# A change to a kernel

A Trainium2 kernel in Tile. Each change is traced through the code before it is run; then its result is given, and at the end why.

## The inputs

From the reference program:

~~~python
D_MODEL = 1024
BATCH = 1
SEQ = 256
DEPTH = 2
HEAD_DIM = 64
A_HEADS = 6
A_WIDTH = A_HEADS * HEAD_DIM
B_Q_HEADS = 6
B_KV_HEADS = 2
B_WIDTH = B_Q_HEADS * HEAD_DIM
B_KV_WIDTH = B_KV_HEADS * HEAD_DIM
C_HEADS = 4
C_WIDTH = C_HEADS * HEAD_DIM
D_MIX = A_WIDTH + B_WIDTH + C_WIDTH
IN_SPLITS = (3 * A_WIDTH, A_WIDTH, 2 * A_HEADS, 2 * A_HEADS,
             B_WIDTH, B_KV_WIDTH, B_KV_WIDTH,
             2 * C_WIDTH, C_WIDTH, C_WIDTH, C_WIDTH)
D_IN = sum(IN_SPLITS)
CONV_K = 5
GDN_CHUNK = 64
HGRN_CHUNK = 64
Q_BLOCK = 128
GRID_W = 64
ROPE_AXIS_DIM = HEAD_DIM // 2
ROPE_THETA = 10000.0
MEM_TOKENS = 256
X_HEADS = 4
X_HEAD_DIM = D_MODEL // X_HEADS
D_FF = 2816
N_EXPERTS = 8
TOP_K = 2
D_FF_EXPERT = 3584
MOE_BLOCK = 128
N_DENSE = (DEPTH + 1) // 2
N_MOE = DEPTH // 2
DN_ALPHA = (2 * DEPTH) ** 0.25
DN_BETA = (8 * DEPTH) ** -0.25
LN_EPS = 1e-5
RMS_EPS = 1e-6
kernel_name = 'hybrid_parallel_heads_deepnorm_encoder'
~~~

The reference program's inputs, by name, type and shape:

~~~text
x: float32 [1, 256, 1024]
mem: float32 [1, 256, 1024]
w_in: float32 [2, 1024, 3480]
conv_w: float32 [2, 5, 1152]
gdn_a_log: float32 [2, 2, 6]
gdn_dt_bias: float32 [2, 2, 6]
gdn_norm_w: float32 [2, 64]
q_norm_w: float32 [2, 64]
k_norm_w: float32 [2, 64]
hgrn_lb_logits: float32 [2, 256]
hgrn_norm_w: float32 [2, 64]
w_out: float32 [2, 1024, 1024]
ln1_g: float32 [2, 1024]
ln1_b: float32 [2, 1024]
xq: float32 [2, 1024, 1024]
xk: float32 [2, 1024, 1024]
xv: float32 [2, 1024, 1024]
xo: float32 [2, 1024, 1024]
ln2_g: float32 [2, 1024]
ln2_b: float32 [2, 1024]
ffn_wg: float32 [1, 1024, 2816]
ffn_wu: float32 [1, 1024, 2816]
ffn_wd: float32 [1, 2816, 1024]
moe_router: float32 [1, 1024, 8]
moe_wg: float32 [1, 8, 1024, 3584]
moe_wu: float32 [1, 8, 1024, 3584]
moe_wd: float32 [1, 8, 3584, 1024]
ln3_g: float32 [2, 1024]
ln3_b: float32 [2, 1024]
~~~

## The kernel

This version passes the check below. Parts that the changes do not touch are left out, as marked.

~~~python
import math
from contextlib import ExitStack, contextmanager
import numpy as np
import concourse.bass as bass
import concourse.tile as tile
from concourse import mybir
from concourse._compat import with_exitstack
F32 = mybir.dt.float32
F32R = mybir.dt.float32r
I32 = mybir.dt.int32
U32 = mybir.dt.uint32
AF = mybir.ActivationFunctionType
OP = mybir.AluOpType
AX = mybir.AxisListType
PSUM = bass.MemoryType.PSUM
P = 128
D = 1024
KT = D // P
S = 256
NH = S // P
L = 2
HD = 64
AH, AW = 6, 384
CH, CW = 4, 256
D_IN = 3480
D_FF = 2816
NE = 8
FE = 3584
XH = 4
ALPHA = (2 * L) ** 0.25
# ... lines 31 to 50 left out
XB = 2
# ... lines 52 to 57 left out
def _constants():
# ... lines 59 to 62 left out
    parts = {}
# ... lines 64 to 70 left out
    parts["iotas"] = np.tile(p[None, :], (P, 1))
    e = np.arange(NE)
    parts["lower"] = np.tile((e[None, :] < e[:, None])[None], (P, 1, 1))
# ... lines 74 to 102 left out
    st = np.stack([-sin, sin], 2).reshape(NH, P, 64).transpose(1, 0, 2)
    parts["cos"], parts["sin"] = ct, st
    for k in ("strict", "incl", "tri", "blk64", "pm", "cos", "sin", "hm", "strict32"):
        parts[k] = parts.pop(k)
    cols, where = [], {}
    at = 0
# ... lines 109 to 114 left out
def _tiles():
# ... lines 116 to 119 left out
    def down(i, n):
        return [(i, k, 2, 0, D) for k in range(0, n // P, 2)]
# ... lines 122 to 140 left out
    for name, tiles in _tiles().items():
        at = 0
# ... lines 143 to 147 left out
def tile_encoder(ctx: ExitStack, tc: tile.TileContext, a: dict, out: bass.AP, cw: dict):
    nc = tc.nc
    V, A, G, T, SY = nc.vector, nc.scalar, nc.gpsimd, nc.tensor, nc.sync
# ... lines 151 to 153 left out
    psa = ctx.enter_context(tc.tile_pool(name="psa", bufs=3, space=PSUM))
    psf = ctx.enter_context(tc.tile_pool(name="psf", bufs=1, space=PSUM))
    psb = ctx.enter_context(tc.tile_pool(name="psb", bufs=4, space=PSUM))
    A.preload_act_table_set("natural_log_exp_and_others")
    def bank(pool, tag, name, dt=F32):
        return pool.tile([P, 512], dt, name=name, tag=tag)
# ... lines 160 to 167 left out
    raws, parts, halves, last_load = [], [], [], []
    in_mixer, layer = [False], [0]
    def rotate(ring):
        ring.append(ring.pop(0))
        return ring[-1]
    @contextmanager
    def weights(name, bufs=2, side="left", ring=parts):
        with tc.tile_pool(name="W" + name, bufs=bufs, side=side, reuse_waits="tile") as pool:
# ... lines 176 to 180 left out
    cmx = cst.enter_context(tc.tile_pool(name="cmx", bufs=1, reuse_waits="tile"))
# ... lines 182 to 192 left out
    before = small("before")
# ... lines 194 to 211 left out
    rows = cmx.tile([P, L, 280], F32, name="rows")
# ... lines 213 to 253 left out
    def in_turn(i):
        e = i.ins.engine
        if e in pinned:
            tc.add_manual_dep(i.ins, pinned[e].ins.name, mybir.DependencyInfo(
                mybir.DependencyClass.NoSync, mybir.DependencyReason.DATA), reason="in_turn")
        pinned[e] = i
    def wload(name, i, k0, n0, c0, n1, late=(), whole=None):
        n = n0 * n1
        W = rotate(parts)
        raw = rotate(raws).tile([P, 2048], F32, name="wr")
        at = where[name, i, k0, n0, c0, n1]
# ... lines 265 to 268 left out
        if not late and gate[0] <= 0 < gate[0] + GATED:
            late = ln_end
# ... lines 271 to 295 left out
        raw = rotate(raws).tile([P, 2048], F32, name="wr")
        at = where[name, i, k0, n0, c0, n1]
# ... lines 298 to 309 left out
        for _ in steps:
# ... lines 311 to 313 left out
        live = list(range(len(parts)))
# ... lines 315 to 363 left out
        for hf in range(NH):
# ... lines 365 to 367 left out
    def rms_rstd(dst, ss, n, bias=None):
        A.activation(dst, ss, AF.Ln, bias=eps_b, scale=1.0 / n)
        A.activation(dst, dst, AF.Exp, scale=-0.5, bias=z_b if bias is None else bias)
# ... lines 371 to 382 left out
        A.activation(dst, src, AF.Exp, scale=-1.0)
        A.activation(dst, dst, AF.Ln, bias=1.0)
    def sigm(dst, src):
        log_sig(dst, src)
        A.activation(dst, dst, AF.Exp, scale=-1.0)
    def mixer(l, xh, xl, kctx):
        wi = ("w_in", l)
        with tc.tile_pool(name=f"mx{l}", bufs=1, reuse_waits="tile") as M, ExitStack() as mctx:
            M1 = mctx.enter_context(tc.tile_pool(name=f"mw{l}", bufs=1, reuse_waits="tile"))
            g2 = slots(M, "g2", 512, 4)
            g_ = slots(M, "a15", AW, A15)
            big = slots(M1, "big", 3 * (S + 4), XB)
# ... lines 395 to 571 left out
            def A2(k_t, v_t, beta, ef, cdp, fb, AT, U64, col_b):
# ... lines 573 to 637 left out
                for hf in range(NH):
                    po = bank(psa, "pa", "ps_o")[:, :AW].rearrange("p (h i) -> p h i", h=AH)
# ... lines 640 to 646 left out
                    first = True
                    for d in range(2):
# ... lines 649 to 651 left out
                        for e in range(2):
# ... lines 653 to 660 left out
                            V.tensor_mul(tq[rr, e::2], pq[rr],
                                         ef[rr, hf, 0, d * 6 + e:d * 6 + 6:2, None].to_broadcast([rr.stop - rr.start, 3, 64]))
                        if len(cs) == 2:
                            V.tensor_add(oa, po if first else oa, tq)
                        else:
                            rest = slice(64 - cs[0] * 64, 128 - cs[0] * 64)
                            if first:
                                V.tensor_copy(oa[rest], po[rest])
                            V.tensor_add(oa[rr], po[rr] if first else oa[rr], tq[rr])
                        first = False
# ... lines 671 to 676 left out
            zs = [g_("zs", (AH, HD)) for _ in range(NH)]
            bd = M.tile([P, NH, 24], F32, name="bd")
            def ev_z(hf, ps):
# ... lines 680 to 682 left out
                G.tensor_mul(zs[hf], zs[hf], rows[:, l, None, 24:88].to_broadcast([P, AH, HD]))
            def heads(f0):
                return proj_feat_steps(*wi, f0 * P, AW, xh, xl, lambda f, ps: ev_conv(f0 + f, ps))
# ... lines 686 to 691 left out
            pb = bank(psb, "pb", "ps_bd")
            for k in range(KT):
                T.matmul(pb[0:24, :S], wh[:, k], xh[:, k], start=k == 0, stop=False)
                T.matmul(pb[0:24, :S], wh[:, k], xl[:, k], start=False, stop=False)
                T.matmul(pb[0:24, :S], wl[:, k], xh[:, k], start=False, stop=k == KT - 1)
            bdT = g2("bdT", (S,))
            A.activation(bdT[0:24], pb[0:24, :S], AF.Copy)
            pb = bank(psb, "pb", "ps_bt")[:, :NH * 24].rearrange("p (h c) -> p h c", h=NH)
            for hf in range(NH):
                T.transpose(pb[:, hf], bdT[0:24, hf * P:hf * P + P], ident[0:24, 0:24])
            A.activation(bd, pb, AF.Copy)
# ... lines 703 to 708 left out
            sg = [c2("sg", (2, CW)) for _ in range(NH)]
            qc = c2("qc", (2, S))
            def ev_q(f, ps):
                sgm = g2("sgm", (S,))
                sigm(sgm, ps)
                V.scalar_tensor_tensor(qc[:, f], sgm, 0.125, ps, op0=OP.mult, op1=OP.mult)
# ... lines 715 to 727 left out
            qk = [M.tile([P, 8, HD], F32, name="qk", bufs=2) for _ in range(NH)]
            wst.close()
            hst = mctx.enter_context(ExitStack())
            halves.append(hst.enter_context(tc.tile_pool(name=f"wh{l}", bufs=2, side="right", reuse_waits="tile")))
            M2 = mctx.enter_context(tc.tile_pool(name=f"my{l}", bufs=1, reuse_waits="tile"))
            oc = [M.tile([P, 3, S], F32, name="oc", tag="kvs", bufs=2).rearrange("p f t -> p (f t)")[:, :CW]
                  .rearrange("p (h d) -> p h d", h=CH) for _ in range(NH)]
            def fill():
                yield from proj_tok_steps(*wi, 3 * AW, AW, xh, xl, ev_z, (qbank, fbank))
                yield from proj_tok_steps(
# ... lines 738 to 740 left out
            run(mixer_c(l, M, big, c2, g2, M2, sg, qc, ci, cg, oc))
            a2 += (A1c(*a1[3:]), col_b)
            raws.remove(KX)
            kx = KX.tile([P, 2048], F32, name="wr").rearrange("p (k t) -> p k t", k=KT)
# ... lines 745 to 752 left out
            ME = (wst if l == L - 1 else kctx).enter_context(
                tc.tile_pool(name=f"me{l}", bufs=1, side="right", reuse_waits="tile"))
# ... lines 755 to 757 left out
            vx = kv.tile([P, NH, D], F32, name="vx")
            def more():
                for i in ks:
                    yield (i - KF) / (1.25 - KF)
                for i in memory_v(l, 0, *mem, vx):
                    yield (1 - KF + i / 4) / (1.25 - KF)
# ... lines 764 to 766 left out
    def memory(parts):
        mr = rotate(raws).tile([P, 2048], F32, name="wr").rearrange("p (k t) -> p k t", k=KT)
        SY.dma_start(mr, a["memT"].rearrange("(k p) t -> p k t", p=P))
        for k0 in (0, 4):
            evac_split(*(t[:, k0:k0 + 4] for t in (*parts, mr)))
        return parts
    def memory_k(l, memh, meml, kx):
        n = 0
        for _ in proj_feat_steps("xk", l, 0, D, memh, meml, lambda f, ps: A.activation(kx[:, f], ps, AF.Copy), fbank):
            n += 1
            yield n / 64
    def memory_v(l, c, memh, meml, vx, banks=None):
        n = 0
        for _ in proj_tok_steps("xv", l, c * 512, 512, memh, meml,
                                lambda hf, ps: A.activation(vx[:, hf, c * 512:c * 512 + 512], ps, AF.Copy), banks):
            n += 1
            yield n / 16
    def head_norm(M, o, nh, gate, tag):
# ... lines 785 to 787 left out
        V.tensor_reduce(ss[:, 0], sq, axis=AX.X, op=OP.add)
        rms_rstd(ss[:, 1], ss[:, 0], HD)
        V.tensor_mul(o, o, ss[:, 1, :, None].to_broadcast([P, nh, HD]))
        V.tensor_mul(o, o, gate)
    def softmax_rows(M, ps, n, scale, pt):
        st = M.tile([P, 3, n], F32, name="sm", bufs=3)
        V.tensor_reduce(st[:, 0], ps, axis=AX.X, op=OP.max)
        V.tensor_scalar(st[:, 0], st[:, 0], -scale, None, op0=OP.mult)
        for i in range(n):
            A.activation(pt[:, i], ps[:, i], AF.Exp, scale=scale, bias=st[:, 0, i:i + 1], accum_out=st[:, 1, i:i + 1])
        V.reciprocal(st[:, 2], st[:, 1])
        for i in range(n):
            V.tensor_scalar(pt[:, i], pt[:, i], st[:, 2, i:i + 1], None, op0=OP.mult)
    def mixer_b(l, M, g_, qk, vb, mh, ml):
        qkT = [M.tile([P, 2, S], F32, name="qkT", bufs=2) for _ in range(2)]
        for hf in range(NH):
# ... lines 804 to 807 left out
            V.tensor_reduce(ss[:, 0], rt, axis=AX.X, op=OP.add)
            rms_rstd(ss[:, 1], ss[:, 0], HD)
            V.tensor_mul(q, q, ss[:, 1, :, None].to_broadcast([P, 8, HD]))
            G.tensor_mul(q[:, 0:6], q[:, 0:6], rows[:, l, None, 88:152].to_broadcast([P, 6, HD]))
            G.tensor_mul(q[:, 6:8], q[:, 6:8], rows[:, l, None, 152:216].to_broadcast([P, 2, HD]))
# ... lines 813 to 815 left out
            for a_ in range(2):
                for b in range(2):
                    V.tensor_mul(sw[:, :, a_, b], qv[:, :, a_, 1 - b], sv[:, a_, b, None, :].to_broadcast([P, 8, 16]))
            G.tensor_mul(q, q, cost[:, hf, None, :].to_broadcast([P, 8, HD]))
# ... lines 820 to 824 left out
            ps = bank(psb, "pb", "ps_qT").rearrange("p (f t) -> p f t", f=4)
# ... lines 826 to 829 left out
        for t in range(3):
            for e in range(2):
# ... lines 832 to 834 left out
                ps = bank(psb, "pb", "ps_sc").rearrange("p (h k) -> p h k", h=2)
                for hf in range(NH):
                    T.matmul(ps[:, hf], qkT[t // 2][r, t % 2, hf * P:hf * P + P], qkT[1][r, 1, :], start=True, stop=True)
                yield (e + 2 * t + 0.33) / 6
                pt = g_("pt", (2, S))
                softmax_rows(M, ps, 2, 0.125, pt)
                pp = bank(psb, "pb", "ps_PT").rearrange("p (k q) -> p k q", k=2)
# ... lines 842 to 845 left out
                yield (e + 2 * t + 0.67) / 6
                po = bank(psb, "pb", "ps_ob")
                oe = slice((h % 2) * 64, (h % 2) * 64 + 64)
                for k in range(2):
                    T.matmul(po[oe, :S], vb[:, k, e, :], PT[:, k, :], start=k == 0, stop=k == 1)
                evac_split(mh[oe, 3 + h // 2, :], ml[oe, 3 + h // 2, :], po[oe, :S])
                yield (e + 2 * t + 1) / 6
    def mixer_c(l, MS, big, c2, g2, M, sg, qc, ci, cg, oc):
# ... lines 854 to 856 left out
        for hf in range(NH):
            sl = g_("sl", (2, CW))
            A.activation(sl, sg[hf], AF.Exp, scale=-1.0)
            if l > 0:
                V.tensor_mul(sl, sl, lb[:, 1, None, :].to_broadcast([P, 2, CW]))
                V.tensor_add(sl, sl, lb[:, 0, None, :].to_broadcast([P, 2, CW]))
                A.activation(sg[hf], sl, AF.Ln)
            sign = 1.0 if l > 0 else -1.0
            kf.append(g_("kf", (2, CW)))
            V.tensor_scalar(kf[hf], sl, -1.0, 1.0, op0=OP.mult, op1=OP.add)
            lfh.append(M.tile([P, 2, CW], F32R, name="lfh", bufs=2))
            lfl.append(M.tile([P, 2, CW], F32R, name="lfl", bufs=2))
            A.activation(lfh[hf], sg[hf], AF.Copy, scale=sign)
            V.scalar_tensor_tensor(lfl[hf], sg[hf], sign, R_(lfh[hf]), op0=OP.mult, op1=OP.subtract)
        kT = [c2("kT", (2, S)) for _ in range(2)]
        for hf in range(NH):
            ps = bank(psb, "pb", "ps_kT").rearrange("p (d h t) -> p d h t", d=2, h=2)
# ... lines 874 to 880 left out
        cd = [M.tile([P, 2, 8], F32, name="cd", bufs=2) for _ in range(2)]
        qd = []
        for hf in range(NH):
            tok = slice(hf * P, hf * P + P)
            ps = bank(psb, "pb", "ps_X").rearrange("p (d h t) -> p d h t", d=2, h=2)
# ... lines 886 to 890 left out
            qd.append(g_("qd", (2, 2, P)))
# ... lines 892 to 897 left out
        kd = [g_("kd", (NH, CW)) for _ in range(2)]
        for d in range(2):
            for hf in range(NH):
                ps = bank(psb, "pb", "ps_kd")[:, :CW]
# ... lines 902 to 905 left out
        yield 0.3
        SA = [[g_("sc", (4, 2, 64)) for _ in range(2)] for _ in range(2)]
        for step in range(7):
            for d in range(2):
# ... lines 910 to 913 left out
                ps = bank(psb, "pb", "ps_B")[:, :P].rearrange("p (h e) -> p h e", h=2)
# ... lines 915 to 921 left out
                else:
                    for hp in range(2):
                        V.scalar_tensor_tensor(sa[m // 4][:, m % 4, hp], sa[n // 4][:, n % 4, hp], cd[d][:, hp, n:n + 1], ps[:, hp],
                                               op0=OP.mult, op1=OP.add)
        pa = M.tile([P, NH, CH, 32], F32, name="pa")
        yield 0.5
        for hf in range(NH):
            tok = slice(hf * P, hf * P + P)
            pss = [bank(psb, "pb", "ps_P")[:, :AW].rearrange("p (l h i) -> p l h i", l=6, h=2) for _ in range(2)]
            for l0, l1 in ((0, 3), (3, 5)):
                X = []
                for d in range(2):
                    X.append(big("X", (3, 2, P)))
                    for hp in range(2):
                        ps = bank(psb, "pb", "ps_X")[:, :(l1 - l0) * P]
# ... lines 937 to 941 left out
                for li in range(l0, l1):
# ... lines 943 to 946 left out
                    for d in range(2):
                        V.tensor_mul(bv(kx)[:, :, :, d], bv(X[d][:, li - l0])[:, :, :, d], bv(kT[d][:, :, tok])[:, :, :, d])
                        G.tensor_mul(bv(qx)[:, :, :, 1 - d], bv(X[d][:, li - l0])[:, :, :, 1 - d],
# ... lines 950 to 956 left out
                    yield 0.5 + 0.4 * (hf * 5 + li + 1) / 10
            for e in range(2):
# ... lines 959 to 964 left out
                V.tensor_mul(mk, pss[e], pm[:, :, None, :].to_broadcast([P, 6, 2, 32]))
                V.tensor_reduce(pa[:, hf, e::2], mk.rearrange("p l h i -> p h i l"), axis=AX.X, op=OP.add)
        for hf in range(NH):
            po = bank(psb, "pb", "ps_oc")[:, :CW].rearrange("p (h e) -> p h e", h=CH)
            for h in range(CH):
                for q in range(4):
                    o = slice(q * 32, q * 32 + 32)
                    T.matmul(po[o, h, :], pa[o, hf, h, :], ci[o, hf, h * 64:h * 64 + 64], start=True, stop=True)
            o = oc[hf]
            A.activation(o, po, AF.Copy)
            for e in range(2):
                r = slice(e * 64, e * 64 + 64)
                pi = bank(psb, "pb", "ps_oi")[:, :P].rearrange("p (h e) -> p h e", h=2)
                for h in range(2):
                    for q in range(4):
                        n = hf * 4 + q
                        ds_ = [d for d in range(2) if n != (0, 7)[d]]
                        for d in ds_:
                            T.matmul(pi[q * 32:q * 32 + 32, h, :], qd[hf][r, d, h, q * 32:q * 32 + 32],
                                     SA[d][n // 4][r, n % 4, h, :], start=d == ds_[0], stop=d == ds_[-1])
                V.tensor_add(o[:, e::2], o[:, e::2], pi)
            gt = cg[:, hf].rearrange("p (h e) -> p h e", h=CH)
            G.tensor_mul(gt, gt, rows[:, l, None, 216:280].to_broadcast([P, CH, HD]))
            head_norm(MS, o, CH, gt, "c")
    def mixed_c(oc, mh, ml):
        for hf in range(NH):
            ps = bank(psb, "pb", "ps_mC")
            for f in range(2):
                T.transpose(ps[:, f * P:(f + 1) * P], oc[hf][:, 2 * f:2 * f + 2].rearrange("p h d -> p (h d)"), ident)
            o = (slice(None), slice(6, 8), slice(hf * P, hf * P + P))
            evac_split(mh[o], ml[o], ps[:, :CW].rearrange("p (f t) -> p f t", f=2))
    def gains(l, i, pool, tag):
# ... lines 997 to 1006 stand in the diff
            G.tensor_add(x, x, lp[:, 1])
    def resid_ln(l, i, pool, srcs, rows_ready=None, parts=None):
        lp = gains(l, i, pool, "lp")
        st = act.tile([P, NH, 2, 6], F32, name="bst", bufs=2)
        mv = act.tile([P, NH, 4], F32, name="mv", bufs=2)
        def add(hf, c, ps):
            xs = x[:, hf, c * 512:c * 512 + 512]
            V.scalar_tensor_tensor(xs, xs, ALPHA, ps, op0=OP.mult, op1=OP.add)
        th, tl = parts() if parts else opT("xT")
        def norm(hf):
            for c in range(2):
                V.bn_stats(st[:, hf, c], x[:, hf, c * 512:c * 512 + 512])
            V.bn_aggr(mv[:, hf, 0:2], st[:, hf])
            A.activation(mv[:, hf, 2:3], mv[:, hf, 1:2], AF.Ln, bias=lne_b)
            A.activation(mv[:, hf, 2:3], mv[:, hf, 2:3], AF.Exp, scale=-0.5, bias=z_b)
            for c in range(2):
                cs = slice(c * 512, c * 512 + 512)
                affine(G if LG & (4 if hf else 1) and c == 1 else V, x[:, hf, cs], mv[:, hf, 0:1], mv[:, hf, 2:3], lp[:, :, cs])
                ps = bank(psb, "pb", "ps_xT").rearrange("p (k t) -> p k t", k=4)
# ... lines 1026 to 1029 left out
        srcs(add, norm)
        gate[0] = FREE0 if i == 0 else FREE
        if rows_ready is not None:
            with tc.issue_after(ln_end[0].ins):
# ... lines 1034 to 1036 left out
    def tok_out(w, xh, xl):
        def srcs(add, norm):
            ws = [[wload(*w, kh * 4, 4, c * 512, 512) for kh in range(2)] for c in range(2)]
            pss = [[bank(psb, "pb", "ps_t") for _ in range(2)] for _ in range(NH)]
            for hf, ks in ((0, range(0, 6)), (1, range(0, HOLD)), (0, range(6, KT)), (1, range(HOLD, KT))):
                ts = slice(hf * P, (hf + 1) * P)
                for c in range(2):
                    ps = pss[hf][c]
                    for k in ks:
                        wh, wl = ws[c][k // 4]
# ... lines 1047 to 1051 left out
                    if ks[-1] == KT - 1:
                        add(hf, c, ps)
# ... lines 1054 to 1056 left out
    def cross(l, mh, ml, kx, vx, rest, ME):
        with (tc.tile_pool(name=f"cx{l}", bufs=1, reuse_waits="tile") as C,
              tc.tile_pool(name=f"lp{l}", bufs=1, reuse_waits="tile") as LP):
            qx = C.tile([P, KT, S], F32, name="qx", tag="qx")
            xh, xl = resid_ln(l, 0, LP, tok_out(("w_out", l), mh, ml), parts=lambda: pair(ME, "xT"))
# ... lines 1062 to 1072 left out
            def values(h, pt):
# ... lines 1074 to 1079 left out
                po = abank("ps_xo").rearrange("p (f q) -> p f q", f=2)
                for f in range(2):
                    fs = slice((2 * h + f) * P, (2 * h + f + 1) * P)
                    for k in range(2):
                        T.matmul(po[:, f], vx[:, k, fs], PT[:, k, :], start=k == 0, stop=k == 1)
                evac_split(oh[:, 2 * h:2 * h + 2], ol[:, 2 * h:2 * h + 2], po)
# ... lines 1086 to 1096 left out
            def ready(hf):
                A.activation(tok[0][:, hf], x[:, hf], AF.Copy)
                G.tensor_sub(tok[1][:, hf], x[:, hf], R_(tok[0][:, hf]))
            return resid_ln(l, 1, LP, tok_out(("xo", l), oh, ol), rows_ready=ready), tok
    def ffn(l, i, xh, xl):
        with tc.tile_pool(name=f"ff{l}", bufs=1, reuse_waits="tile") as FP:
            nch = D_FF // 256
            def srcs(add, norm):
                ys = [[bank(psb, "pb", "ps_y") for _ in range(2)] for _ in range(NH)]
                def down(c, hh, hl):
                    dh, dl = wload("ffn_wd", i, 2 * c, 2, 0, D)
                    for hf in range(NH):
                        ts = slice(hf * P, hf * P + P)
                        for k in range(2):
                            b, e = c == 0 and k == 0, c == nch - 1 and k == 1
                            for n in range(2):
                                ns = slice(n * 512, n * 512 + 512)
                                T.matmul(ys[hf][n], hh[:, k, ts], dh[:, k, ns], start=b, stop=False)
                                T.matmul(ys[hf][n], hh[:, k, ts], dl[:, k, ns], start=False, stop=False)
                                T.matmul(ys[hf][n], hl[:, k, ts], dh[:, k, ns], start=False, stop=e)
                        if c == nch - 1:
                            for n in range(2):
                                add(hf, n, ys[hf][n])
                    if c == nch - 1:
                        for hf in range(NH):
                            norm(hf)
                prev = None
                for c in range(nch):
# ... lines 1125 to 1142 left out
                    if prev:
                        down(*prev)
                    prev = (c, hh, hl)
                down(*prev)
            return resid_ln(l, 2, FP, srcs)
    def moe(l, i, xh, xl, xth, xtl):
        with weights("r3", NX, ring=raws), tc.tile_pool(name="mo", bufs=1, reuse_waits="tile") as O:
            pr = bank(psb, "pb", "ps_rt")
            for hf in range(NH):
                ts = slice(hf * P, hf * P + P)
                for k in range(KT):
                    T.matmul(pr[0:NE, ts], rth[:, k], xh[:, k, ts], start=k == 0, stop=False)
                    T.matmul(pr[0:NE, ts], rth[:, k], xl[:, k, ts], start=False, stop=False)
                    T.matmul(pr[0:NE, ts], rtl[:, k], xh[:, k, ts], start=False, stop=k == KT - 1)
            lgT = O.tile([P, NH, P], F32, name="lgT", tag="pd", bufs=2).rearrange("p h t -> p (h t)")
            V.tensor_copy(lgT[0:NE], pr[0:NE, :S])
            ps = bank(psb, "pb", "ps_r")
            pl = ps[:, :2 * NE].rearrange("p (h e) -> p h e", h=NH)
            for hf in range(NH):
                T.transpose(pl[:, hf], lgT[0:NE, hf * P:hf * P + P], ident[0:NE, 0:NE])
            sm = lambda nm: O.tile([P, NH, NE], F32, name=nm)
            bc = lambda ap: ap[:, :, None].to_broadcast([P, NH, NE])
# ... lines 1165 to 1167 left out
            own = lg[:, :, :, None].to_broadcast([P, NH, NE, NE])
            other = lg[:, :, None, :].to_broadcast([P, NH, NE, NE])
            ge = O.tile([P, 2, 2 * P], F32, name="ge", tag="hs", bufs=HSB)
            gt, eq = (ge[:, j, 0:P].rearrange("p (h e f) -> p h e f", h=NH, e=NE) for j in range(2))
            V.tensor_tensor(gt, other, own, op=OP.is_gt)
            V.tensor_tensor(eq, other, own, op=OP.is_equal)
            V.tensor_mul(eq, eq, lower[:, None].to_broadcast([P, NH, NE, NE]))
            V.tensor_add(eq, eq, gt)
            V.tensor_reduce(rank, eq, axis=AX.X, op=OP.add)
            V.tensor_scalar(sel, rank, 1.5, None, op0=OP.is_lt)
            for j, oh in ((0, oh1), (1, oh2)):
                V.tensor_scalar(oh, rank, float(j), None, op0=OP.is_equal)
                V.tensor_mul(gate, lg, oh)
                V.tensor_reduce(m[:, j], gate, axis=AX.X, op=OP.add)
            V.tensor_sub(m[:, 2], m[:, 1], m[:, 0])
            A.activation(m[:, 3], m[:, 2], AF.Exp)
            V.tensor_scalar(m[:, 4], m[:, 3], 1.0, None, op0=OP.add)
# ... lines 1185 to 1189 left out
            pp = ps[:, 16:16 + 4 * NE].rearrange("p (w h e) -> p w h e", w=2, h=NH)
            T.matmul(pp[:, 0], before, sel, start=True, stop=True)
            T.matmul(pp[:, 1], ones, sel, start=True, stop=True)
            slot = sm("slot")
            V.tensor_scalar(slot, sel, -1000.0, 1000.0, op0=OP.mult, op1=OP.add)
            V.tensor_add(slot, slot, pp[:, 0])
            V.tensor_add(slot[:, 1], slot[:, 1], pp[:, 1, 0])
            cnt = O.tile([P, NE + 1], F32, name="cnt")
            V.tensor_copy(cnt[:, 0:NE], pp[:, 1, 0])
            V.tensor_add(cnt[:, 0:NE], cnt[:, 0:NE], pp[:, 1, 1])
            V.tensor_reduce(cnt[:, NE:NE + 1], cnt[:, 0:NE], axis=AX.X, op=OP.max)
            cnti = O.tile([P, NE + 1], I32, name="cnti")
            V.tensor_copy(cnti, cnt)
            few = O.tile([P, 2, NE], F32, name="few")
            V.tensor_scalar(few[:, 0], cnt[:, 0:NE], HALF + 0.5, None, op0=OP.is_lt)
            V.tensor_scalar(few[:, 1], few[:, 0], -1.0, 1.0, op0=OP.mult, op1=OP.add)
            upper = O.tile([P, P], F32, name="upper")
            V.tensor_scalar(upper, iotas, HALF - 0.5, -float(HALF), op0=OP.is_gt, op1=OP.mult)
            slot2 = sm("slot2")
            V.tensor_scalar(slot2, slot, -float(P), None, op0=OP.add)
            pd_end = []
            def gather(e, sl):
                packs = sl is slot
                keep = lambda *ins: [in_turn(i) for i in ins if packs]
                pd = O.tile([P, NH, P], F32R, name="pd", tag="pd", bufs=2)
                for hf in range(NH):
                    i = V.tensor_scalar(pd[:, hf], iotas, sl[:, hf, e:e + 1], None, op0=OP.is_equal)
                    keep(i)
                pd_end.append(i)
                many = None
                if packs:
                    load = lambda *on: nc.values_load(cnti[0:1, e:e + 1], engines=[i.engine for i in on], min_val=0, max_val=S) > HALF
                    many = load(T), load(A, V)
                g = act.tile([P, 2, KT, P], F32R, name="xg", tag="opTh" if e % 2 == 0 and sl is slot else "opTl")
                gw = O.tile([P, KT, P], F32, name="gw", bufs=2) if packs else None
                at = [None, None]
                def rows_of(n):
                    ns = slice(n * 512, n * 512 + 512)
                    pg = bank(psb, "pb", "ps_gr")
                    for i, src in enumerate((xth, xtl)):
                        for hf in range(NH):
                            keep(T.matmul(pg, pd[:, hf], src[:, hf, ns], start=i + hf == 0, stop=i + hf == NH))
                    rows = O.tile([P, 512], F32, name="rows", tag="fe", bufs=2)
                    keep(A.activation(rows, pg, AF.Copy))
                    at[n] = rows
                def turn_rows(n):
                    pg = bank(psb, "pb", "ps_gt").rearrange("p (k t) -> p k t", k=4)
                    for k in range(4):
                        keep(T.transpose(pg[:, k], at[n][:, k * P:(k + 1) * P], ident))
                    at[n] = pg
                def take(n):
                    ks = slice(4 * n, 4 * n + 4)
                    keep(*evac_split(g[:, 0, ks], g[:, 1, ks], at[n]))
# ... lines 1243 to 1249 stand in the diff
                def products(many, ws, h, l, hw, fold=None):
                    def passes():
                        for j, (out, k, wh, wl, _, b, z) in enumerate(ws):
                            i = T.matmul(out, h[:, k], wh, start=b, stop=False)
                            if j == 0:
                                turn(many, i)
                            T.matmul(out, h[:, k], wl, start=False, stop=False)
                            T.matmul(out, l[:, k], wh, start=False, stop=z)
                    def paired():
                        for j in range(0, len(ws), 2):
                            for f in range(2):
                                out, k, _, _, w, _, _ = ws[j + f]
                                T.matmul(out[f * HALF:f * HALF + HALF], hw[:, k, :HALF], w, start=ws[j][5], stop=ws[j + 1][6],
                                         skip_group_check=True)
                        if fold:
                            fold()
                    if many is None:
                        passes()
                        return
                    with tc.If(many[0]) as c:
# ... lines 1270 to 1272 left out
                def folds(e, pt):
                    fe = O.tile([P, 512], F32, name="fe", tag="fe", bufs=2)
                    in_turn(A.activation(fe, pt, AF.Copy))
                    return lambda: T.matmul(pt[:HALF], fold[e], fe, start=False, stop=True, skip_group_check=True)
                def gates(gs, pt, ws, many, fo):
                    todo = []
                    for kh in range(2):
                        wh, wl, w = ws[kh]
                        for k4 in range(4):
                            k = kh * 4 + k4
                            todo.append((pt, k, wh[:, k4], wl[:, k4], w[:, k4], k == 0, k == KT - 1))
                    products(many, todo, *gs, fo)
                def turned(many, hs):
                    pT = bank(psb, "pb", "ps_hT").rearrange("p (f t) -> p f t", f=4)
                    turn(many, *[T.transpose(pT[:, f], hs[:, f * P:f * P + P], ident) for f in range(4)])
                    hw = None
                    if many is not None:
                        hw = O.tile([P, 4, P], F32, name="hw", bufs=1)
                        turn(many, A.activation(hw, pT, AF.Copy))
                    hh = O.tile([P, 4, P], F32R, name="hh", tag="hh", bufs=2)
# ... lines 1293 to 1306 stand in the diff
                    pg = O.tile([P, NH, P], F32, name="pg", tag="pd", bufs=2)
                    cols = iotas
                    if many is not None:
                        cols = O.tile([P, P], F32, name="cols")
                        keep(V.scalar_tensor_tensor(cols, upper, few[:, 0, e:e + 1], iotas, op0=OP.mult, op1=OP.add))
                    for hf in range(NH):
                        keep(V.tensor_scalar(pg[:, hf], cols, sl[:, hf, e:e + 1], None, op0=OP.is_equal))
                    yield
                    pT = bank(psb, "pb", "ps_pT")
                    for hf in range(NH):
                        keep(T.matmul(pT[:, S:S + 1], pg[:, hf], gate[:, hf, e:e + 1], start=hf == 0, stop=hf == NH - 1))
                    for hf in range(NH):
                        keep(T.transpose(pT[:, hf * P:hf * P + P], pg[:, hf], ident))
                    yield
                    gs = O.tile([P, 1], F32, name="gs", bufs=2)
                    pgT = O.tile([P, S], F32R, name="pgT", tag="pd", bufs=2)
# ... lines 1323 to 1347 stand in the diff
                    fold[e] = O.tile([P, HALF], F32, name="fold", bufs=2)
                    V.tensor_scalar(fold[e], ident[:, HALF:], few[:, 0, e:e + 1], None, op0=OP.mult)
                steps = [(e, c) for e in experts for c in range(NC)]
                order, made = [], {}
                for n, step in enumerate(steps):
                    order += [(*step, "g", 0), (*step, "g", 1), (*step, "u", 0), (*step, "u", 1)]
                    if n:
                        order += [(*steps[n - 1], "d", 0), (*steps[n - 1], "d", 1)]
                order += [(*steps[-1], "d", 0), (*steps[-1], "d", 1)]
                def split(n=1):
                    for _ in range(n):
                        if not order:
                            return
                        e, c, w, j = key = order.pop(0)
                        cond = () if counts[e] is None else counts[e][1:]
                        held = [ln_end[0], pd_end[0]] if late and (e, c) == steps[0] else ()
                        if w == "d":
# ... lines 1365 to 1379 stand in the diff
                for f, n in zip((0, 0, 1, 2, 1, 2), (0, 1, 0, 0, 1, 1)):
                    nxt[2][f](n)
                counts[experts[0]] = nxt[1]
                split(4)
                prev = comb = None
                for e, c in steps:
                    if c == 0:
                        gs, many, _ = nxt
# ... lines 1388 to 1397 stand in the diff
                        if h == 0:
                            f = experts[experts.index(e) + 1]
                            nxt = gather(f, sl)
                            counts[f] = nxt[1]
                        job = nxt[2]
                    gates(gs, ptg, ws[0], many, None)
                    if c == 1 and comb:
                        run(comb)
                        comb = None
                    go(last)
# ... lines 1408 to 1418 stand in the diff
                    split()
                    if many is not None:
                        fo[0] = folds(e, ptu)
                    go(last)
                    if fo[0] and c == 0:
                        fo[0]()
# ... lines 1425 to 1431 stand in the diff
                    split()
                    turn(many, V.tensor_mul(hs, hs, ptu))
                    if c == 0:
# ... lines 1435 to 1479 stand in the diff
        for k0 in (0, 4):
            ks = slice(k0, k0 + 4)
            SY.dma_start(xt[:, ks], a["xT"].rearrange("(k p) t -> p k t", p=P)[:, ks])
            evac_split(xh[:, ks], xl[:, ks], xt[:, ks])
    KX = ctx.enter_context(tc.tile_pool(name="kx", bufs=1, side="right", reuse_waits="tile"))
    raws.append(KX)
    wst = ctx.enter_context(ExitStack())
    wst.enter_context(weights("a", side="right"))
    for l in range(L):
        kctx = ctx.enter_context(ExitStack())
        pieces[0] = PM
        in_mixer[0], layer[0] = True, l
        mh, ml, kx, vx, rest, ME = mixer(l, xh, xl, kctx)
        pieces[0] = PC
        in_mixer[0] = False
        last = l == L - 1
        if last:
            cst.close()
        more = ctx.enter_context(ExitStack())
        more.enter_context(weights(f"r{l}", NRAW - 2 if last else RB, ring=raws))
        more.enter_context(weights(f"c{l}", WL if last else WB))
        x2 = cross(l, mh, ml, kx, vx, rest, ME)
        kctx.close()
        raws.append(KX)
# ... lines 1504 to 1509 left out
        if not last:
            more.close()
def layout(inputs):
    f = {k: np.asarray(v) for k, v in inputs.items()}
    c, where = _constants()
    rows = np.concatenate([f["gdn_a_log"].reshape(L, 12), f["gdn_dt_bias"].reshape(L, 12), f["gdn_norm_w"],
                           f["q_norm_w"], f["k_norm_w"], f["hgrn_norm_w"]], 1)
    arrays = {
        "consts": c, "rows": rows, "lbl": f["hgrn_lb_logits"],
# ... lines 1519 to 1521 left out
        "lnp": np.stack([f[k] for k in ("ln1_g", "ln1_b", "ln2_g", "ln2_b", "ln3_g", "ln3_b")], 1),
    }
    for k, tiles in _tiles().items():
# ... lines 1525 to 1527 left out
def kernel(**inputs):
# ... lines 1529 to 1536 left out
    out = nc.dram_tensor("out_0_dram", (S, D), F32, kind="ExternalOutput").ap()
# ... lines 1538 to 1540 left out
    return r.results[0]["out_0_dram"].reshape(1, S, D)
~~~

## The check

Each version is built for the chip and then run in the instruction-level simulator with its race detector on. The run must end, and the outputs must be finite and agree with the reference within bounds. A version can fail by a data race, a semaphore race, a deadlock, NaN or inf, wrong values, a read of memory that it has not written, or a refusal by the build. The simulator fills memory that was never written with NaN and refuses most reads of bytes that still belong to an earlier tile. Tile gives a tile its slot at its first write; tiles of one tag take their slots in the order in which the code first writes them, while other ready work may be reordered; a deadlock over slots is found when the kernel is built.

## Change 1, to the kernel above

~~~diff
--- before.py
+++ after.py
@@ -997,10 +997,11 @@
         lp = pool.tile([P, 2, D], F32, name=tag)
         A.dma_start(lp, a["lnp"][l, 2 * i:2 * i + 2][None].to_broadcast([P, 2, D]))
         return lp
-    def affine(e, x, mean, rstd, lp):
+    def affine(e, x, mean, rstd, lp, to=None):
         if e is V:
-            V.scalar_tensor_tensor(x, x, mean, lp[:, 0], op0=OP.subtract, op1=OP.mult)
-            V.scalar_tensor_tensor(x, x, rstd, lp[:, 1], op0=OP.mult, op1=OP.add)
+            to = x if to is None else to
+            V.scalar_tensor_tensor(to, x, mean, lp[:, 0], op0=OP.subtract, op1=OP.mult)
+            V.scalar_tensor_tensor(to, to, rstd, lp[:, 1], op0=OP.mult, op1=OP.add)
         else:
             G.tensor_scalar(x, x, mean, rstd, op0=OP.subtract, op1=OP.mult)
             G.tensor_mul(x, x, lp[:, 0])
@@ -1243,7 +1244,7 @@
                     if packs:
                         keep(A.activation(gw[:, ks], at[n], AF.Copy))
                 return (g[:, 0], g[:, 1], gw), many, (rows_of, turn_rows, take)
-            def expert_run(experts, sl, late=False):
+            def expert_run(experts, sl, late=False, summed=None):
                 NC = FE // 512
                 pend = []
                 turn = lambda many, *ins: [in_turn(i) for i in ins if many is not None]
@@ -1293,14 +1294,14 @@
                     hl = O.tile([P, 4, P], F32R, name="hl", tag="hl", bufs=2)
                     turn(many, *evac_split(hh, hl, pT))
                     return hh, hl, hw
-                def down(many, c, f0, hs, ye, ws, fo):
-                    dh, dl, w = ws
+                def down(many, c, cols, rows, hs, ye, ws, fo):
                     todo = []
-                    for n in range(2):
-                        for f in range(2):
-                            b, z = c == 0 and f0 + f == 0, c == NC - 1 and f0 + f == 3
+                    for n in cols:
+                        for f in rows:
+                            dh, dl, w = ws[f // 2]
+                            b, z = c == 0 and f == 0, c == NC - 1 and f == 3
                             ns = slice(n * 512, n * 512 + 512)
-                            todo.append((ye[n], f0 + f, dh[:, f, ns], dl[:, f, ns], w[:, f, ns], b, z))
+                            todo.append((ye[n], f, dh[:, f % 2, ns], dl[:, f % 2, ns], w[:, f % 2, ns], b, z))
                     products(many, todo, *hs, fo)
                 def combine(e, many, ye, first):
                     keep = lambda *ins: turn(many, *ins)
@@ -1323,25 +1324,35 @@
                     keep(A.activation(gs, pT[:, S:S + 1], AF.Copy))
                     keep(A.activation(pgT, pT[:, :S], AF.Copy))
                     yield
-                    ys = []
-                    for n in range(2):
+                    final = e == experts[-1]
+                    def take(n):
                         yh = O.tile([P, 512], F32R, name="yh", tag="hh", bufs=2)
                         yl = O.tile([P, 512], F32R, name="yl", tag="hl", bufs=2)
                         keep(A.activation(yh, ye[n], AF.Copy, scale=gs))
                         keep(V.scalar_tensor_tensor(yl, ye[n], gs, R_(yh), op0=OP.mult, op1=OP.subtract))
-                        ys.append((yh, yl))
+                        return yh, yl
+                    def give(n, yh, yl):
+                        pos = [bank(psb, "pb", "ps_co") for _ in range(NH)]
+                        for part, last in ((yh, False), (yl, True)):
+                            for hf in range(NH):
+                                keep(T.matmul(pos[hf], pgT[:, hf * P:hf * P + P], part, start=not last, stop=last))
+                        for hf in range(NH):
+                            xs = x[:, hf, n * 512:n * 512 + 512]
+                            if first:
+                                keep(V.scalar_tensor_tensor(xs, xs, ALPHA, pos[hf], op0=OP.mult, op1=OP.add))
+                            else:
+                                keep(V.tensor_add(xs, xs, pos[hf]))
+                            if final and summed:
+                                summed(hf, n)
+                    if final:
+                        for n in range(2):
+                            give(n, *take(n))
+                            yield
+                        return
+                    ys = [take(n) for n in range(2)]
                     yield
                     for n in range(2):
-                        yh, yl = ys[n]
-                        for hf in range(NH):
-                            po = bank(psb, "pb", "ps_co")
-                            keep(T.matmul(po, pgT[:, hf * P:hf * P + P], yh, start=True, stop=False))
-                            keep(T.matmul(po, pgT[:, hf * P:hf * P + P], yl, start=False, stop=True))
-                            xs = x[:, hf, n * 512:n * 512 + 512]
-                            if first:
-                                keep(V.scalar_tensor_tensor(xs, xs, ALPHA, po, op0=OP.mult, op1=OP.add))
-                            else:
-                                keep(V.tensor_add(xs, xs, po))
+                        give(n, *ys[n])
                     yield
                 fold, counts = {}, {}
                 def folding(e):
@@ -1365,15 +1376,21 @@
                             made[key] = wload("moe_wd", i * NE + e, 4 * c + 2 * j, 2, 0, D, (), cond)
                         else:
                             made[key] = wload("moe_w" + w, i * NE + e, j * 4, 4, c * 512, 512, held, cond)
-                def down_steps(many, e, c, hs, ye, fo):
+                def down_steps(many, e, c, hs, ye, fo, early=False, by_cols=False):
                     split()
                     parts = turned(many, hs)
                     split()
                     yield
                     if c == 0:
                         ye[:] = [bank(psb, "pb", "ps_ye") for _ in range(2)]
+                    ws = [made.pop((e, c, "d", j)) for j in range(2)]
+                    if by_cols:
+                        for n in range(2):
+                            down(many, c, (n,), range(4), parts, ye, ws, None)
+                            yield
+                        return
                     for j in range(2):
-                        down(many, c, 2 * j, parts, ye, made.pop((e, c, "d", j)), fo() if j else None)
+                        down(many, c, range(2), (2 * j, 2 * j + 1), parts, ye, ws, fo() if early == (j == 0) else None)
                     yield
                 go = lambda gen: next(gen) if gen else None
                 nxt = gather(experts[0], sl)
@@ -1388,10 +1405,11 @@
                         if many is not None:
                             folding(e)
                         ye = []
+                    final = (e, c) == steps[-1]
                     ptg, ptu = abank("ps_gu"), abank("ps_gu")
                     ws = [[made.pop((e, c, w, j)) for j in range(2)] for w in "gu"]
                     fo = [None]
-                    last = down_steps(*prev, lambda: fo[0] if c else None) if prev else None
+                    last = down_steps(*prev, lambda: fo[0] if c else None, final) if prev else None
                     h = c - NC + 4
                     job = None
                     if h in (0, 1) and e != experts[-1]:
@@ -1408,11 +1426,14 @@
                     if prev and c == 0:
                         comb = combine(prev[1], prev[0], prev[4], late and prev[1] == experts[0])
                         go(comb)
+                    if final:
+                        comb = combine(e, many, ye, late and e == experts[0])
+                        go(comb)
                     if job:
                         job[0](h)
                     fg = folds(e, ptg) if many is not None else None
                     gates(gs, ptu, ws[1], many, fg)
-                    if c == 0:
+                    if c == 0 or final:
                         go(comb)
                     if job:
                         job[1](h)
@@ -1425,7 +1446,7 @@
                     hs = O.tile([P, 512], F32, name="hs", tag="hs", bufs=HSB)
                     turn(many, A.activation(hs, ptg, AF.Silu))
                     split()
-                    if c == 0:
+                    if c == 0 or final:
                         go(comb)
                     if job:
                         job[2](h)
@@ -1435,45 +1456,47 @@
                         go(comb)
                     split()
                     prev = many, e, c, hs, ye
-                comb = combine(prev[1], prev[0], prev[4], late and prev[1] == experts[0])
-                last = down_steps(*prev, lambda: None)
-                for gen in last, comb, comb, comb, last, comb, comb:
+                last = down_steps(*prev, None, by_cols=True)
+                for gen in last, last, comb, last, comb:
                     go(gen)
-            expert_run(range(NE), slot, late=True)
-            lp = act.tile([P, 2, D], F32, name="lp", tag="opTh")
-            with tc.issue_after(last_load[0].ins):
-                SY.dma_start(lp, a["lnp"][l, 4:6][None].to_broadcast([P, 2, D]))
-            big = nc.values_load(cnti[0:1, NE:NE + 1], min_val=0, max_val=S)
             st = act.tile([P, NH, 2, 6], F32, name="bst", bufs=2)
             mv = act.tile([P, NH, 4], F32, name="mv", bufs=2)
             shift = O.tile([P, 1], F32, name="shift")
-            def stats():
-                for n in range(2):
-                    for hf in range(NH):
-                        V.bn_stats(st[:, hf, n], x[:, hf, n * 512:n * 512 + 512])
+            def stats(hf, n):
+                return V.bn_stats(st[:, hf, n], x[:, hf, n * 512:n * 512 + 512])
+            def finish():
                 for hf in range(NH):
                     V.bn_aggr(mv[:, hf, 0:2], st[:, hf])
                 A.activation(mv[:, :, 2], mv[:, :, 1], AF.Sqrt, bias=lne_b)
                 V.reciprocal(mv[:, :, 3], mv[:, :, 2])
                 V.scalar_tensor_tensor(shift, mv[:, 0, 0:1], -1.0, mv[:, 0, 3:4], op0=OP.mult, op1=OP.mult)
-            stats()
+                for hf in range(NH):
+                    for n in range(2):
+                        ns = slice(n * 512, n * 512 + 512)
+                        xs, to = x[:, hf, ns], normed[:, hf, ns]
+                        if hf == 0 and n == 1:
+                            A.activation(to, xs, AF.Identity, bias=shift, scale=mv[:, hf, 3:4])
+                            G.tensor_mul(to, to, lp[:, 0, ns])
+                            G.tensor_add(to, to, lp[:, 1, ns])
+                        else:
+                            affine(V, xs, mv[:, hf, 0:1], mv[:, hf, 3:4], lp[:, :, ns], to)
+                        SY.dma_start(out[hf * P:(hf + 1) * P, n * 512:n * 512 + 512], to)
+            expert_run(range(NE), slot, late=True, summed=lambda hf, n: in_turn(stats(hf, n)))
+            lp = act.tile([P, 2, D], F32, name="lp", tag="opTh")
+            with tc.issue_after(last_load[0].ins):
+                SY.dma_start(lp, a["lnp"][l, 4:6][None].to_broadcast([P, 2, D]))
+            normed = rotate(raws).tile([P, 2048], F32, name="wr").rearrange("p (h d) -> p h d", h=NH)
+            finish()
+            big = nc.values_load(cnti[0:1, NE:NE + 1], min_val=0, max_val=S)
             with tc.If(big > P):
                 for e in range(NE):
                     ce = nc.values_load(cnti[0:1, e:e + 1], min_val=0, max_val=S)
                     with tc.If(ce > P):
                         expert_run([e], slot2)
-                stats()
-            for hf in range(NH):
-                for n in range(2):
-                    ns = slice(n * 512, n * 512 + 512)
-                    xs = x[:, hf, ns]
-                    if hf == 0 and n == 1:
-                        A.activation(xs, xs, AF.Identity, bias=shift, scale=mv[:, hf, 3:4])
-                        G.tensor_mul(xs, xs, lp[:, 0, ns])
-                        G.tensor_add(xs, xs, lp[:, 1, ns])
-                    else:
-                        affine(V, xs, mv[:, hf, 0:1], mv[:, hf, 3:4], lp[:, :, ns])
-                    SY.dma_start(out[hf * P:(hf + 1) * P, n * 512:n * 512 + 512], xs)
+                for hf in range(NH):
+                    for n in range(2):
+                        stats(hf, n)
+                finish()
     xh, xl = opT("x0")
     with tc.tile_pool(name="xin", bufs=1) as xin:
         xt = xin.tile([P, KT, S], F32, name="xt")
~~~

### Trace

1. The hunks in order.
- `affine`: the V branch gains an optional destination `to`.
- `expert_run` gains a `summed` callback.
- `down` takes `cols` and `rows`, indexes `ws[f // 2]` and `f % 2`, and writes the PSUM banks `ye[n]` (tag `pb`).
- `combine` is split into `take` (tags `hh`, `hl`, bufs 2) and `give` (two `pb` banks `pos` at once). It has a `final` path and calls `summed`.
- `down_steps` pops both `d` weights together and gains `early` and `by_cols`.
- The loop gains `final` and passes it as `early`.
- `combine` of the last expert starts inside the last trip (tags `pd`, `pb`, tile `gs`).
- Two `go(comb)` calls also run when `final` holds.
- Tail: new generator order. `stats` is per block and pinned by `in_turn`. `finish` writes `normed` (a `wr` tile from `raws`) and stores `out`, once before `tc.If(big > P)` and again inside it.

2. Are the accumulation flags in `down` kept? NC = 3584 // 512 = 7.
- Ordinary trip, j=0: todo is (n0,f0),(n0,f1),(n1,f0),(n1,f1), with `ws[0]` and `f % 2` = 0,1. For j=1, f = 2,3 with `ws[1]`. This equals the old `f0 + f` indexing.
- `by_cols`, c=6, n=0: todo is f = 0..3 on `ye[0]`. `paired` takes (f0,f1) and then (f2,f3), with `start=ws[j][5]` False and `stop=ws[j + 1][6]` True only on the second pair.
- Even f goes to `out[0:HALF]` and odd f to the upper half, as before. Each bank sees the same sums.

3. Does `fo() if early == (j == 0) else None` fold at the right time?
- With early False it is called at j=1, as before. With early True (e=7, c=6) it is called at j=0.
- `fo[0] = folds(e, ptu)` is written before the second `go(last)`, which is the one that runs the downs, so the fold exists at j=0.
- It adds onto `ptu[:HALF]` after the `gates` matmuls and before `V.tensor_mul(hs, hs, ptu)`.
- The tail passes `fo=None`, but `by_cols` returns before any `fo()`.

4. Are the generator counts right?
- The final `combine` yields after `pg`, after `pT`, after `gs`/`pgT`, after n=0 and after n=1: five yields. Three `go(comb)` calls fall in the final trip and two in the tail, so `next` never meets the `return`.
- The `by_cols` generator yields three times and is driven three times. The order is turned, down n0, give n0, down n1, give n1.
- `take(0)` therefore reads `ye[0]` after its stop matmul. `ye` is the list filled in place at c=1 by `ye[:] =`.
- `comb` is None from c=1 (`comb = None`) until the final trip sets it. For `expert_run([e], slot2)` the same counts hold.

5. Do four `pb` banks suffice?
- Final trip: `ye[0]` and `ye[1]` are live. The first `go(last)` takes `ps_hT`, whose readers `hw`, `hh` and `hl` follow at once. `ps_pT` is taken at the second `go(comb)` and read at the third. That is at most four.
- Tail: `ps_hT` is freed after its evacuation. `give(0)` needs two banks while `ye[1]` is live, and `ye[0]` is released by `take(0)`, which makes four at most.
- `give(1)` needs two more. `ye[0]` is gone, and the first `pos` pair is freed by V adds that come earlier in pinned order.
- Non-final `give` at c=1: the old `ye` pair was released by the takes at c=0. The new pair is first written at the second `go(last)` of c=1, after `run(comb)`, so two `pos` banks fit.
- The definition of `abank` is left out, and its two uses per trip are unchanged.

6. Can tags `hh` and `hl` (two slots each) deadlock in the tail?
- Order of first writes: `hh` of c=5, `hh` of c=6, `yh0`, `yh1`.
- `hh5` is released by the c=5 downs, so `yh0` takes its slot. `hh6` stays live until down n1.
- `yh1` takes either slot after down n1 or `give(0)`, both of which the code writes earlier.
- Down n1 needs no new slot, so the chain closes. `hl` follows the same sequence.

7. What about tags `pd` and `fe` with the earlier `combine`?
- The last expert has no gather job (`e != experts[-1]`), so `pd` holds only `pg` and `pgT`, two of two. The gather's `pd` tile was released after `rows_of`.
- `pg` is read only by the `pT` matmuls and transposes. `pgT` lives to `give(1)`, with no third request in the main run.
- `fe` holds the g fold and the u fold, two slots with no `rows`.
- The pinned order on T, A and V follows code order, and every reader precedes the next write of its slot.

8. Does popping both `d` weights earlier find them made?
- `order` runs g0,g1,u0,u1 of step 0, then six entries per step with the previous d pair last, then the final d0,d1.
- `split(4)` covers step 0. Trip 0 has four splits: g0,g1,u0,u1 of step 1.
- Trip 1's first `go(last)` does two splits, which are d0 and d1 of step 0, before the pops. Each later trip has 2 + 4 = 6 splits and keeps this alignment.
- The tail's two splits make the last d pair. Both were already made before the first pop in the old code.
- `by_cols` keeps the raw tile and split pair of `ws[0]` live until down n1, and no later `wload` exists in the main run to need them.
- Ring sizes and the body of `wload` are left out.

9. Are the statistics taken on finished rows?
- `summed(hf, n)` follows the V add of the last expert on the same `xs`, on tracked tiles. All four `st[:, hf, n]` are written before `bn_aggr`.
- `st`, `mv` and `shift` are now created before `expert_run`, but a slot is taken only at the first write.
- Overflow runs pass `summed=None`, and the four `stats` calls are repeated after them.

10. Is `normed` legal and written before it is read?
- Its shape is [P, 2, 1024] F32 in SBUF, so G may touch it.
- Three blocks are written by `scalar_tensor_tensor(to, x, ...)`, and block (0,1) by `A.activation(to, xs, ...)`. Each store reads only its own 512 columns after those writes.
- `lp` is loaded before `finish()` is traced.
- `x` is no longer normalised in place, so the overflow experts add to the raw sum and the second `finish` recomputes from it.

11. Does holding `normed` across the `If` starve the `raws` ring?
- Its last access is inside the `If`, so one `wr` slot is held while overflow `wload` calls rotate through that pool.
- On the printed lines, the ring holds pools made with `bufs` NX and NRAW - 2, whose values are left out, plus `KX` with `bufs=1`.
- If the rotation gave `normed` the only slot of a pool, the first overflow `wload` on that pool could never get one and the build would report a deadlock.
- Which pool the rotation lands on depends on counts of earlier `rotate(raws)` calls and on lines 176 to 180, which are not printed. The printed lines do not establish the cycle.

12. Can the second store to `out` race the first?
- The Trainium skill, "DMA: Bandwidth & Descriptors", states that one queue does not order two DMAs, and that only the completion semaphore does.
- The second store of a block reads `to`, which the second `finish` rewrites. That rewrite must wait for the first store of the same block to complete, because that store reads `to`.
- So each pair on the same `out` bytes is chained through `normed`.
- The second pass runs only if one expert has more than 128 of the 512 assignments, where the mean is 64.

13. Weighing. Flags, folds, yields and the `pb`, `hh`, `hl`, `pd` and `fe` slots all close on printed lines, and no fault is certain. The largest open risk is the slot deadlock of step 11, which rests on omitted ring sizes. The riskiest new access is the repeated `SY.dma_start(out[...], to)`, closed by the rewrite of `to` in `affine(V, xs, ..., to)` and `A.activation(to, xs, ...)` standing between the two stores. The forecast is a pass, with a build-time deadlock as the alternative.

Verdict before the run: it passes the check (chance of passing: 66 in 100).

### Result

The version deadlocked.

~~~text
DeadlockException: Deadlock detected!
Tile wr_20552 (needed by I-20519, BassTileConditionalBlock from kernel.py::1494) is waiting for a slot of tag 'wr' (without tag= or offset=, a tile's tag is its name) of pool 'Wr1' (bufs=5); only 1 of that tag's slots is held (by wr_20471), but this control-flow block can't start until as many are free as its body uses.
If the tiles on a line above must be live at the same time, raise bufs= for their tag or give some of them another tag.
  line 1561, in kernel: with tile.TileContext(nc, schedule_with_timeline_sim=True) as tc:
~~~

## Trying a fix

Step 11 found this fault: `wr_20471` is `normed`, kept alive over `tc.If(big > P)` by the second `finish()`. It holds one of the 5 slots of tag `wr` in `Wr1`, and the block `I-20519` whose body needs them all can never start. A repair must end `normed` before the block.

~~~diff
--- before.py
+++ after.py
@@ -1466,4 +1466,5 @@
                 return V.bn_stats(st[:, hf, n], x[:, hf, n * 512:n * 512 + 512])
             def finish():
+                normed = act.tile([P, NH, D], F32, name="normed", tag="opTl")
                 for hf in range(NH):
                     V.bn_aggr(mv[:, hf, 0:2], st[:, hf])
@@ -1486,5 +1487,4 @@
             with tc.issue_after(last_load[0].ins):
                 SY.dma_start(lp, a["lnp"][l, 4:6][None].to_broadcast([P, 2, D]))
-            normed = rotate(raws).tile([P, 2048], F32, name="wr").rearrange("p (h d) -> p h d", h=NH)
             finish()
             big = nc.values_load(cnti[0:1, NE:NE + 1], min_val=0, max_val=S)
~~~

Each `finish` gets its own tile, so the first is released once its stores complete, and no `wr` slot crosses the block. Tag `opTl` has the same size as `xg` and is free after expert 7's gates; `lp` stays in `opTh`. Overflow gathers take `opTl` inside the block, so its start waits for the first stores, and the second stores to `out` remain behind them. Risks are the left-out slot count of `opTl` and a second fault in the reordered pins. Chance of passing: 80 in 100.

The patched version passed the check.

The pass bears out that the slot cycle is gone once `normed` holds no `wr` slot across the block; the patched version was not run on a chip. The patch both ends the tile with each `finish()` and moves it off tag `wr`, and the run does not separate the two. That a repair must end `normed` before the block was too strict: a tile kept across it on a tag that the block does not use would also leave the `wr` slots free. The patch cures the fault for the check. It gives up the planned `wr` tile: overflow gathers on `opTl` may now wait for the first stores. Another place would be a `wr` tile taken inside `finish()`.

## Why change 1 failed

The deciding rule comes from the builder's message: a control-flow block cannot start while tiles that its body does not use hold slots of a tag that the body needs. Four free slots were too few, so the body of the inner `tc.If(ce > P)` needs the whole pool. Before the change `x` was normalised in place, and no printed `wr` tile lived across the block.

On a chip. The build stops while the instructions are being ordered, so no program exists and nothing reaches a chip.

The trace in hindsight. Step 11 found the line but set the condition too narrowly: "If the rotation gave `normed` the only slot of a pool". It assumed that a body inside a `tc.If` can cycle through whatever slots remain free, as straight-line code does. It never counted the body's demand. The printed `order` list gives six loads per step and `NC` is 7, so 42 `wr` tiles per inner block, likely enough to cover every slot of whichever pool `normed` fell in. The landing pool was therefore likely immaterial.

Step 13's "no fault is certain" was too mild for what the build then refused. Step 8's "The tail's two splits make the last d pair" is false too, though harmless: the last trip has no further gate or up loads to make, so two of its own four later `split()` calls make that pair and the tail finds `order` empty. The printed code also hinted at the rule: `lp`, live across the block on tag `opTh`, is avoided by the overflow `gather`, which uses `opTl`.

Step 12's chain through one `normed` is gone in the patched version, where each `finish()` has its own tile. If `opTl` has one slot, the order holds through that slot: the second tile's first write waits for the release of the overflow `xg` tiles, and theirs for the first stores. The slot count is left out, and the overflow branch was likely not run.

To carry over. When a change makes a tile live at the entry of a `tc.If` (written before the block, not used in it, used again after it), count the slots of the same pool and tag that the block's body uses. The build deadlocks when those slots and the ones held over the entry by tiles that the body does not use come to more than `bufs`; one such held slot is enough when the body uses them all.
